# Attention part of the mixer regrouped by block pairs on PE, ScalarE and VectorE, and the two retention read-out semaphores merged into one

A Trainium2 kernel in raw Bass, reviewed for correctness before it was run.

## The reference

~~~python
import jax, jax.numpy as jnp
from jax import lax
import numpy as np
D_MODEL = 1024
BATCH = 1
SEQ = 2048
DEPTH = 1
HEAD_DIM = 64
ATT_Q_HEADS = 6
ATT_KV_HEADS = 2
ATT_GROUP = ATT_Q_HEADS // ATT_KV_HEADS
RET_HEADS = 6
POOL_WIDTH = D_MODEL - (ATT_Q_HEADS + RET_HEADS) * HEAD_DIM
POOL_WINDOWS = (2, 4, 8, 16)
POOL_GROUPS = len(POOL_WINDOWS)
POOL_GROUP_WIDTH = POOL_WIDTH // POOL_GROUPS
WINDOW = 128
BLOCK = 128
RET_CHUNK = 128
N_BUCKETS = 32
MAX_DISTANCE = 128
D_FF = 4 * D_MODEL
RMS_EPS = 1e-6
ROPE_BASE = 10000.0
NEG_INF = -1e30
ATT_Q_W = ATT_Q_HEADS * HEAD_DIM
ATT_KV_W = ATT_KV_HEADS * HEAD_DIM
RET_W = RET_HEADS * HEAD_DIM
IN_SIZES = (ATT_Q_W, ATT_KV_W, ATT_KV_W, RET_W, RET_W, RET_W, RET_W, POOL_WIDTH)
IN_WIDTH = sum(IN_SIZES)
SPLIT_POINTS = tuple(int(v) for v in np.cumsum(IN_SIZES)[:-1])
MIX_WIDTH = ATT_Q_W + RET_W + POOL_WIDTH
kernel_name = "hybrid_swa_retention_pool_block"
def rms_norm(x, g):
    xf = x.astype(jnp.float32)
    y = xf * lax.rsqrt(jnp.mean(xf * xf, axis=-1, keepdims=True) + RMS_EPS)
    return (y * g.astype(jnp.float32)).astype(x.dtype)
def t5_bucket(dist):
    max_exact = N_BUCKETS // 2
    n = np.maximum(dist, 0)
    large = max_exact + (np.log(np.maximum(n, 1) / max_exact)
                         / np.log(MAX_DISTANCE / max_exact)
                         * (N_BUCKETS - max_exact)).astype(np.int64)
    large = np.minimum(large, N_BUCKETS - 1)
    return np.where(n < max_exact, n, large).astype(np.int32)
def sliding_window_attention(q, k, v, sinks, rel_bias):
    B, S = q.shape[0], q.shape[1]
    N = S // BLOCK
    qb = q.reshape(B, N, BLOCK, ATT_KV_HEADS, ATT_GROUP, HEAD_DIM)
    kb = k.reshape(B, N, BLOCK, ATT_KV_HEADS, HEAD_DIM)
    vb = v.reshape(B, N, BLOCK, ATT_KV_HEADS, HEAD_DIM)
    def with_prev(t):
        prev = jnp.pad(t, ((0, 0), (1, 0), (0, 0), (0, 0), (0, 0)))[:, :-1]
        return jnp.concatenate([prev, t], axis=2)
    kk, vv = with_prev(kb), with_prev(vb)
    i = np.arange(BLOCK)[:, None]
    j = np.arange(2 * BLOCK)[None, :]
    dist = BLOCK + i - j
    band = (dist >= 0) & (dist < WINDOW)
    in_cur = j >= BLOCK
    blk = jnp.arange(N)[:, None, None]
    valid = jnp.asarray(band)[None] & ((blk > 0) | jnp.asarray(in_cur)[None])
    bias = rel_bias.astype(jnp.float32)[t5_bucket(dist)]
    bias = jnp.transpose(bias, (2, 0, 1)).reshape(ATT_KV_HEADS, ATT_GROUP, BLOCK, 2 * BLOCK)
    scores = jnp.einsum('bnihgd,bnjhd->bnhgij', qb, kk).astype(jnp.float32)
    scores = scores * (HEAD_DIM ** -0.5) + bias
    scores = jnp.where(valid[None, :, None, None], scores, NEG_INF)
    sink = sinks.astype(jnp.float32).reshape(ATT_KV_HEADS, ATT_GROUP)[None, None, :, :, None]
    m = jnp.maximum(scores.max(axis=-1), sink)
    p = jnp.exp(scores - m[..., None])
    denom = p.sum(axis=-1) + jnp.exp(sink - m)
    o = jnp.einsum('bnhgij,bnjhd->bnihgd', p, vv.astype(jnp.float32))
    o = o / jnp.transpose(denom, (0, 1, 4, 2, 3))[..., None]
    return o.reshape(B, S, ATT_Q_W).astype(q.dtype)
def rotary(x, pos):
    inv = 1.0 / (ROPE_BASE ** jnp.linspace(0.0, 1.0, HEAD_DIM // 2, dtype=jnp.float32))
    ang = pos.astype(jnp.float32)[:, None] * inv[None, :]
    cos = jnp.cos(ang)[None, :, None, :]
    sin = jnp.sin(ang)[None, :, None, :]
    xf = x.astype(jnp.float32).reshape(x.shape[:-1] + (HEAD_DIM // 2, 2))
    x1, x2 = xf[..., 0], xf[..., 1]
    return jnp.stack([x1 * cos - x2 * sin, x1 * sin + x2 * cos], axis=-1).reshape(x.shape)
def retention(q, k, v, g):
    B, S = q.shape[0], q.shape[1]
    C = RET_CHUNK
    N = S // C
    H, d = RET_HEADS, HEAD_DIM
    pos = jnp.arange(S)
    qf = rotary(q, pos)
    kf = rotary(k, pos) * (d ** -0.5)
    vf = v.astype(jnp.float32)
    lg = jnp.log(1.0 - 2.0 ** (-5.0 - jnp.arange(H, dtype=jnp.float32)))
    idx = jnp.arange(C, dtype=jnp.float32)
    diff = idx[:, None] - idx[None, :]
    dmask = jnp.where(diff >= 0, jnp.exp(lg[:, None, None] * jnp.maximum(diff, 0.0)), 0.0)
    qc = qf.reshape(B, N, C, H, d)
    kc = kf.reshape(B, N, C, H, d)
    vc = vf.reshape(B, N, C, H, d)
    inner = jnp.einsum('bnihd,bnjhd->bnhij', qc, kc) * dmask
    inner = jnp.einsum('bnhij,bnjhe->bnihe', inner, vc)
    zeta = jnp.exp(lg[:, None] * (C - 1.0 - idx)[None, :])
    U = jnp.einsum('bnjhd,bnjhe,hj->nbhde', kc, vc, zeta)
    g_chunk = jnp.exp(lg * C)[None, :, None, None]
    def step(R, u):
        return R * g_chunk + u, R
    _, R_prev = lax.scan(step, jnp.zeros((B, H, d, d), jnp.float32), U)
    xi = jnp.exp(lg[None, :] * (idx[:, None] + 1.0))
    cross = jnp.einsum('bnihd,nbhde->bnihe', qc, R_prev) * xi[None, None, :, :, None]
    o = inner + cross
    o = o * lax.rsqrt(jnp.mean(o * o, axis=-1, keepdims=True) + RMS_EPS)
    o = o.reshape(B, S, H, d)
    out = jax.nn.silu(g.astype(jnp.float32)) * o
    return out.reshape(B, S, RET_W).astype(q.dtype)
def pool_mixer(u, pool_w, pool_scale):
    B, S = u.shape[0], u.shape[1]
    uf = u.astype(jnp.float32)
    csp = jnp.pad(jnp.cumsum(uf, axis=1), ((0, 0), (1, 0), (0, 0)))
    t = jnp.arange(S)
    groups = []
    for gi, w in enumerate(POOL_WINDOWS):
        sl = slice(gi * POOL_GROUP_WIDTH, (gi + 1) * POOL_GROUP_WIDTH)
        lo = jnp.maximum(t + 1 - w, 0)
        win_sum = csp[:, 1:, sl] - csp[:, lo, sl]
        cnt = (t + 1 - lo).astype(jnp.float32)[None, :, None]
        groups.append(win_sum / cnt - uf[..., sl])
    pooled = jnp.stack(groups, axis=2)
    mixed = jnp.einsum('bsgc,gcd->bsgd', pooled, pool_w.astype(jnp.float32))
    mixed = mixed.reshape(B, S, POOL_WIDTH) * pool_scale.astype(jnp.float32)
    return mixed.astype(u.dtype)
def mixer_sublayer(x, norm_g, w_in, sinks, rel_bias, pool_w, pool_scale, w_out):
    B, S = x.shape[0], x.shape[1]
    h = rms_norm(x, norm_g)
    z = h @ w_in
    qa, ka, va, qr, kr, vr, gr, up = jnp.split(z, SPLIT_POINTS, axis=-1)
    ya = sliding_window_attention(
        qa.reshape(B, S, ATT_Q_HEADS, HEAD_DIM),
        ka.reshape(B, S, ATT_KV_HEADS, HEAD_DIM),
        va.reshape(B, S, ATT_KV_HEADS, HEAD_DIM), sinks, rel_bias)
    yr = retention(qr.reshape(B, S, RET_HEADS, HEAD_DIM),
                   kr.reshape(B, S, RET_HEADS, HEAD_DIM),
                   vr.reshape(B, S, RET_HEADS, HEAD_DIM),
                   gr.reshape(B, S, RET_HEADS, HEAD_DIM))
    yp = pool_mixer(up, pool_w, pool_scale)
    y = jnp.concatenate([ya, yr, yp], axis=-1)
    return x + y @ w_out
def mlp_sublayer(x, norm_g, w_up, w_down):
    h = rms_norm(x, norm_g)
    return x + jnp.square(jax.nn.relu(h @ w_up)) @ w_down
def setup_inputs(seed: int = 0) -> dict:
    key = jax.random.key(seed)
    ks = jax.random.split(key, 12)
    f32 = jnp.float32
    nrm = lambda k, s: jax.random.normal(k, s, dtype=f32)
    return {
        "x": nrm(ks[0], (BATCH, SEQ, D_MODEL)),
        "attn_norm_g": 1.0 + 0.1 * nrm(ks[1], (DEPTH, D_MODEL)),
        "w_in": nrm(ks[2], (DEPTH, D_MODEL, IN_WIDTH)) * D_MODEL ** -0.5,
        "attn_sinks": 0.5 * nrm(ks[3], (DEPTH, ATT_Q_HEADS)),
        "rel_bias": 0.5 * nrm(ks[4], (N_BUCKETS, ATT_Q_HEADS)),
        "pool_w": nrm(ks[5], (DEPTH, POOL_GROUPS, POOL_GROUP_WIDTH, POOL_GROUP_WIDTH)) * POOL_GROUP_WIDTH ** -0.5,
        "pool_scale": 1.0 + 0.1 * nrm(ks[6], (DEPTH, POOL_WIDTH)),
        "w_out": nrm(ks[7], (DEPTH, MIX_WIDTH, D_MODEL)) * MIX_WIDTH ** -0.5,
        "mlp_norm_g": 1.0 + 0.1 * nrm(ks[8], (DEPTH, D_MODEL)),
        "w_up": nrm(ks[9], (DEPTH, D_MODEL, D_FF)) * D_MODEL ** -0.5,
        "w_down": nrm(ks[10], (DEPTH, D_FF, D_MODEL)) * D_FF ** -0.5,
        "final_norm_g": 1.0 + 0.1 * nrm(ks[11], (D_MODEL,)),
    }
def reference(x, attn_norm_g, w_in, attn_sinks, rel_bias, pool_w, pool_scale, w_out,
              mlp_norm_g, w_up, w_down, final_norm_g):
    for layer in range(DEPTH):
        x = mixer_sublayer(x, attn_norm_g[layer], w_in[layer], attn_sinks[layer], rel_bias,
                           pool_w[layer], pool_scale[layer], w_out[layer])
        x = mlp_sublayer(x, mlp_norm_g[layer], w_up[layer], w_down[layer])
    return rms_norm(x, final_norm_g)
_drawn_inputs = setup_inputs
def setup_inputs(seed=0):
    import zlib
    import numpy as np
    out = dict(_drawn_inputs(seed))
    spreads = {}
    factors = {'attn_sinks': 8.0}
    for name, (base, spread) in spreads.items():
        noise = np.random.default_rng([zlib.crc32(name.encode()), seed]).standard_normal(out[name].shape)
        drawn = base * np.exp(spread * noise) if base else spread * noise
        out[name] = __import__('jax').numpy.asarray(drawn.astype(out[name].dtype))
    for name, factor in factors.items():
        out[name] = (out[name] * factor).astype(out[name].dtype)
    return out
~~~

## The kernel before

This version passed the check below.

Parts that the change does not touch are left out, as marked.

~~~python
from contextlib import ExitStack
import numpy as np
import concourse.bass as bass
from concourse import mybir
P = 128
D = 1024
SEQ = 2048
HEAD = 64
NQH, NKV, NRET = 6, 2, 6
GROUP = NQH // NKV
POOLW = 256
WINDOWS = (2, 4, 8, 16)
FF = 4 * D
EPS = 1e-6
NEG = -1e30
NBUCKET = 32
MAXDIST = 128
SCALE = HEAD ** -0.5
C = D // P
QT = 512
NQ = SEQ // QT
NB = QT // P
PASS = 1024
NPASS = SEQ // PASS
HALF = PASS // 2
TB = HALF // P
NPAIR = FF // (2 * P)
PAIRS = NPASS * NPAIR
NK = 7
GP = 4
NGRP = NPASS * (NPAIR // GP)
STEPS = NK * NGRP
RAW = 3
BASE = 1152
KEEP = 4960
RING = 6
STAGE = 3
NU = 27
TABW = 2 * NB * HEAD + 32
PADW = 16
F32 = mybir.dt.float32
F32R = mybir.dt.float32r
ALU = mybir.AluOpType
ACT = mybir.ActivationFunctionType
AX = mybir.AxisListType.X
CST = {}
# ... lines 47 to 51 left out
CSTW = _at
T_GROUP, T_UP1, T_OA, T_OR, NT = 6, 18, 19, 27, 35
GSTEPS = C * (T_UP1 - T_GROUP) // 8
WARM = 16
C_ORDER = (5, 6, 7, 0, 1, 2, 3, 4)
X_PARTS = ((5, 6), (6, 8), (0, 2), (2, 5))
SCALED = (3, 5, T_UP1)
# ... lines 59 to 64 left out
SLOT = 3 * [0, 1, 2, 3, 4, 5] + [1, 0, 2, 3, 4, 5, 1, 2, 3]
# ... lines 66 to 82 left out
def build(nc, x, xt, wmix, wup, wdn, cst, tab, onehot, gmix, gmlp, gfin, sinks, rel_bias, pool_w, pool_scale, out):
    x2_dram = nc.dram_tensor("x2_dram", (SEQ, D), F32).ap()
    u_dram = nc.dram_tensor("u_dram", (NPASS, NK, NPAIR // GP, P, GP, HALF), F32).ap()
    rows_dram = nc.dram_tensor("bias_rows_dram", (NQH, P * 384), F32).ap()
    with ExitStack() as ctx:
# ... lines 88 to 91 left out
        def ps(name):
            return ctx.enter_context(nc.psum_tensor(name, [P, 512], F32))
        def sem(name):
            return ctx.enter_context(nc.semaphore(name))
        arena = ctx.enter_context(nc.sbuf_tensor("arena", [P, 228192 // 4], F32))
# ... lines 97 to 131 left out
        R = work("R", 91904, [P, 3 * P])
# ... lines 133 to 169 left out
        XN_AT = (0, 4096, 8192, 196608, 217088)
# ... lines 171 to 249 left out
        kz_done = Events(sem("kz_done"), 4)
        qktr_done = Events(sem("qktr_done"), 8)
        qkT_evac = Events(sem("qkT_evac"), 8)
        rs_done = Events(sem("rs_done"), 8)
        pm_done = Events(sem("pm_done"), 8)
        ro_done = Events(sem("ro_done"), 4)
        ru_done = Events(sem("ru_done"), 4)
        rg_done = Events(sem("rg_done"), 4)
        R_done = Events(sem("R_done"), 8)
        osb_done = Events(sem("osb_done"), 4)
        sqr_done = Events(sem("sqr_done"), 4)
        th_done = Events(sem("th_done"), 4)
        ss6_done = Events(sem("ss6_done"), 4)
        v6_done = Events(sem("v6_done"), 8)
        r6_done = Events(sem("r6_done"), 4)
        s6_done = Events(sem("s6_done"), 4)
        gate_done = Events(sem("gate_done"), 4)
        gated_done = Events(sem("gated_done"), 8)
        ytr_done = Events(sem("ytr_done"), 4)
        yRhi_done = Events(sem("yRhi_done"), 4)
# ... lines 270 to 315 left out
        SLICE = (1, 2, 3, 0)
# ... lines 317 to 319 left out
        H_FROM = (A11, A12, A21, A22, None, A12, A11, A21)
        H_SLOT = (0, 1, 2, 3, 4, 5, 6, 6)
        HX_SLOT = (0, 1, 2, 3, 4, 0, 1, 2), (2, 2, 2, 2, 2, 2, 2, 2)
        HI_SEQ = (0, 1, 7, 3, 4, 2, 5, 6), (0, 1, 3, 7, 4, 2, 5, 6)
        V_NAMES = (("lo0", "lo1", "lo7", "lo3", "S1", "S2", "S4", "S3", "lo4", "lo2", "lo5", "lo6"),
                   ("S1", "lo0", "lo1", "lo3", "lo7", "S2", "S4", "S3", "lo4", "lo2", "lo5", "lo6"))
        V_SEQ = [[(n, b) for n in names for b in range(TB)] for names in V_NAMES]
# ... lines 327 to 372 left out
        D_FROM = (B11, B21, B22, B21, B11, B22, B12)
        E_FROM = {0: B12, 4: B12, 6: B22}
        E_STEPS = [s for s in range(STEPS) if s // GP % NK in E_FROM]
        DSUM_STEPS = [s for s in range(STEPS) if s // GP % NK in (0, 2, 3, 4, 6)]
# ... lines 377 to 647 left out
        def _(pool):
# ... lines 649 to 695 left out
            def kz_of(q, b):
                pool.wait_ge(qk_done.sem, qk_done.now(q, b))
                pool.wait_ge(ru_done.sem, ru_done.before(q, b))
                pool.tensor_tensor(kz_view(b).rearrange("p (h d) -> p h d", h=6),
                                   zt[:, b, 384:768].rearrange("p (h d) -> p h d", h=6),
# ... lines 701 to 771 left out
                pool.tensor_tensor(var[:, c], var[:, c], ssum2[:, 0:1], ALU.add).then_inc(var3_done, 1)
                pool.wait_ge(var3_done, n + 2)
                pool.tensor_tensor(rstd[:, c], var[:, c], mhalf[:, 0:1], ALU.pow).then_inc(rstd3_done, 1)
            for n in range(4 * TB - 1):
                inv_rms3(n)
            inv_rms3_last(4 * TB - 1)
        @block.scalar
        def _(act):
            for e in (sq_done, rb_done, xhi_done, whi_done, z_evac, v_evac, exp_done, yAhi_done, qkT_evac,
                      osb_done, sqr_done, th_done, yRhi_done, yPhi_done, sq2_done, *x2_stored):
                act.sem_inc(e.sem, e.primed)
            def split_hi(q, u):
                act.wait_ge(st_full[u % STAGE].sem, st_full[u % STAGE].now(q, u // STAGE))
                same, owner = slot_owner(u)
                if same:
                    if released_half_way(owner):
                        act.wait_ge(half_tile_done.sem, half_tile_done.now(q, (owner - 6) // 4))
                    else:
                        act.wait_ge(tile_done.sem, tile_done.now(q, last_tile_of_unit(owner)))
                    act.wait_ge(wlo_done.sem, wlo_done.now(q, owner))
                else:
                    act.wait_ge(tile_done.sem, tile_done.before(q, last_tile_of_unit(owner)))
                act.activation(ring_hi[:, SLOT[u % NU], :], stage[:, u % STAGE, :], ACT.Copy).then_inc(whi_done.sem, 1)
            def square_x(q, b):
                act.wait_ge(xq_full[b].sem, xq_full[b].now(q, 0))
                if b:
                    act.wait_ge(sq_done.sem, sq_done.now(q, b - 1))
                else:
                    act.wait_ge(sq2_done.sem, sq2_done.before(q, NB - 1))
                act.activation(junk[:, :], xq[:, b, :], ACT.Square, scale=D ** -0.5, accum_out=ssum[:, b:b + 1]).then_inc(sq_done.sem, 1)
            def square_x2(q, b):
                act.wait_ge(x2_evac.sem, x2_evac.now(q, 8 + 2 * b + 1))
                if b == 0:
                    act.wait_ge(sq_done.sem, sq_done.now(q, NB - 1))
                else:
                    act.wait_ge(sq2_done.sem, sq2_done.now(q, b - 1))
                act.activation(junk[:, :], xq[:, b, :], ACT.Square, scale=D ** -0.5,
                               accum_out=ssum2[:, bass.ds(q * NB + b, 1)]).then_inc(sq2_done.sem, 1)
                act.wait_ge(sq2_done.sem, sq2_done.now(q, b))
                act.dma_start(x2_dram[bass.ds(q * QT + b * P, P), :], xq[:, b, :]).then_inc(x2_stored[b].sem, 16)
            def x_hi(q, i, ahead):
                c = C_ORDER[i]
# ... lines 814 to 817 left out
                else:
                    act.wait_ge(s_gain, 16)
                act.activation(hT_hi[:, c, :], xT[:, c, :], ACT.Copy, scale=gcol[:, c:c + 1]).then_inc(xhi_done.sem, 1)
            def rb_copy(q):
                act.wait_ge(rbmm_done.sem, rbmm_done.now(q, 0))
                ev, k = evac_of(T_UP1)
                act.wait_ge(ev.sem, ev.before(q, k))
                act.activation(rb[:, :], T1[:, :], ACT.Copy).then_inc(rb_done.sem, 1)
            def evac_T(q, t):
                act.wait_ge(tile_done.sem, tile_done.now(q, t))
                if t < 3:
                    dst = qT[:, t, :]
                else:
                    act.wait_ge(mix_done.sem, mix_done.before(q, 1))
                    dst = vT[:, :]
                act.activation(dst, dense[t % 3][:, :], ACT.Copy).then_inc(z_evac.sem, 1)
            def evac_v(q):
                act.wait_ge(vtr_done.sem, vtr_done.now(q, 0))
                act.wait_ge(carried.sem, carried.now(q, 1))
                for b in range(NB):
                    act.wait_ge(rstd_done.sem, rstd_done.now(q, b))
                    act.activation(vtok[:, b + 1, :], T0[:, b * P:(b + 1) * P], ACT.Copy, scale=rstd[:, b:b + 1]).then_inc(v_evac.sem, 1)
            def evac_G(q, t):
                act.wait_ge(tile_done.sem, tile_done.now(q, T_GROUP + t))
                g, b = divmod(t, NB)
                act.wait_ge(rstd_done.sem, rstd_done.now(q, b))
                act.activation(zt[:, b, 512 * g:512 * g + 512], dense[(T_GROUP + t) % 3][:, :],
                               ACT.Copy, scale=rstd[:, b:b + 1]).then_inc(z_evac.sem, 1)
            def exps(q, i):
                b, g = i // 2, i % 2
                k = i % 2
                act.wait_ge(nmax_done.sem, nmax_done.now(q, i))
                for h in range(3):
                    act.activation(score_buf(b)[:, k, 256 * h:256 * h + P], score_buf(b)[:, k, 256 * h:256 * h + P], ACT.Exp,
                                   bias=nmax[:, k, h:h + 1], accum_out=rsum[:, k, h:h + 1]).then_inc(exp_done.sem, 1)
                act.wait_ge(sde_done.sem, sde_done.now(q, i))
                act.activation(ses[:, k, :], sde[:, k, :], ACT.Exp).then_inc(exp_done.sem, 1)
            def yA_high(q, b):
                act.wait_ge(o_done.sem, o_done.now(q, b))
                if b == 0:
                    act.wait_ge(tile_done.sem, tile_done.before(q, T_OR - 1))
                act.activation(yA_hi[:, :, b * P:(b + 1) * P],
                               OB[:, 0:384].rearrange("p (c t) -> p c t", c=3), ACT.Copy).then_inc(yAhi_done.sem, 1)
            def evac_qkT(q, b):
                for k in range(2):
                    act.wait_ge(qktr_done.sem, qktr_done.now(q, 2 * b + k))
                    if k == 0:
# ... lines 865 to 868 left out
                        else:
                            act.wait_ge(ro_done.sem, ro_done.now(q, b - 2))
                    act.activation(qkT[b % 2][:, 384 * k:384 * k + 384], (T0, T1)[k][:, 0:384], ACT.Copy).then_inc(qkT_evac.sem, 1)
            def tanh_of(q, b):
                evacuated(act, q, T_GROUP + 8 + b)
                if b < 2:
                    act.wait_ge(gate_done.sem, gate_done.before(q, b + 2))
                else:
                    act.wait_ge(gate_done.sem, gate_done.now(q, b - 2))
                act.activation(thb[:, b % 2, :], gate_view(b), ACT.Tanh, scale=0.5).then_inc(th_done.sem, 1)
            def ret_out(q, b):
                act.wait_ge(ro_done.sem, ro_done.now(q, b))
                act.wait_ge(qktr_done.sem, qktr_done.now(q, 2 * b + 1))
                act.activation(osb_view(b), OB[:, 0:384], ACT.Copy).then_inc(osb_done.sem, 1)
                if b:
                    act.wait_ge(ss6_done.sem, ss6_done.now(q, b - 1))
                else:
                    act.wait_ge(o_done.sem, o_done.now(q, 3))
                act.activation(sq, OB[:, 0:384], ACT.Square).then_inc(sqr_done.sem, 1)
            def yR_high(q, b):
                act.wait_ge(ytr_done.sem, ytr_done.now(q, b))
                act.activation(hT_hi[:, 0:3, b * P:(b + 1) * P], T0[:, 0:384].rearrange("p (c t) -> p c t", c=3),
                               ACT.Copy).then_inc(yRhi_done.sem, 1)
            def yP_high(q, cc):
                act.wait_ge(mix_done.sem, mix_done.now(q, cc))
                act.activation(hT_hi[:, 3 + cc, :], T1[:, :], ACT.Copy, scale=pscale[:, cc:cc + 1]).then_inc(yPhi_done.sem, 1)
            def h_evac(p, i):
                half, b = i // TB, i % TB
                for j in range(2):
# ... lines 898 to 901 left out
                    dst = hraw[:, SLICE[b], ((A11, A12), (A21, A22))[half][j], :]
                    act.activation(dst, bank[5 + (n + 1) % 3][:, :], ACT.Copy).then_inc(h_evac_done, 1)
            def w_high(n, k):
                if direct(n):
# ... lines 906 to 912 left out
                elif k > 1 or n == 1:
                    act.wait_ge(tile_done.sem, tile_done.now(NQ - 1, NT - 1))
                act.activation(w_hi[w_slot(n, k)][:, :, :].rearrange("p c n -> p (c n)"), w_source(n, k), ACT.Copy).then_inc(w_hi_done, 1)
            def h_high(p, k):
                for b in range(TB):
# ... lines 918 to 927 left out
                    act.activation(h_hi[H_SLOT[k]][:, :, cols_of(b)], h_source(k, b).rearrange("p (c t) -> p c t", c=4),
                                   ACT.Copy).then_inc(h_hi_done, 1)
            def chain_out(n, i):
                act.wait_ge(prod_done, product_at(n, 2 * i))
# ... lines 932 to 939 left out
                else:
                    if last > 0:
                        act.wait_ge(c_done, c_at(last, 3))
                    dst = t4
                act.activation(dst[:, :], bank[n % 2][:, :], ACT.Copy).then_inc(t_done, 1)
            def relu_square(n, i):
                v = (ua[n % 2][:, :], ur[:, 0, :])[i]
                act.wait_ge(c_done, c_at(n, (0, 3)[i]))
                act.activation(v, v, ACT.Relu).then_inc(r_done, 1)
                act.wait_ge(r_done, r_at(n, 2 * i))
                act.activation(v, v, ACT.Square).then_inc(r_done, 1)
            def relu_22(n):
                act.wait_ge(prod_done, product_at(n, 6))
                act.wait_ge(ur_stored, 16 * n)
                act.activation(ur[:, 2, :], bank[n % 2][:, :], ACT.Relu).then_inc(r_done, 1)
            def square_22(n):
                act.wait_ge(r_done, r_at(n, 4))
                act.activation(ur[:, 2, :], ur[:, 2, :], ACT.Square).then_inc(r_done, 1)
            def direct_relu(n, i):
                v = (ua[n % 2][:, :], ur[:, 0, :], ur[:, 3, :], ur[:, 2, :])[i]
# ... lines 960 to 969 left out
            def direct_square(n, i):
                v = (ua[n % 2][:, :], ur[:, 0, :], ur[:, 3, :], ur[:, 2, :])[i]
                act.wait_ge(r_done, r_at(n, 2 * i))
                act.activation(v, v, ACT.Square).then_inc(r_done, 1)
            def direct_out(n, i):
                direct_relu(n, i)
                direct_square(n, i)
            def mixer_act(q, last):
# ... lines 978 to 988 left out
                split_hi(q, 6)
                split_hi(q, 7)
                split_hi(q, 8)
                evac_T(q, 4)
                split_hi(q, 9)
                split_hi(q, 10)
                split_hi(q, 11)
                exps(q, 0)
                evac_v(q)
                for i in range(8):
                    if i % 2:
                        evac_G(q, 3 * (i // 2) + 1)
                    if i == 2:
                        split_hi(q, 12)
                        split_hi(q, 13)
                    if i in (2, 4, 6):
                        yA_high(q, i // 2 - 1)
                    if i == 3:
                        split_hi(q, 14)
                        split_hi(q, 15)
                    if i == 5:
                        split_hi(q, 16)
                        split_hi(q, 17)
                    if i == 7:
                        tanh_of(q, 1)
                        split_hi(q, 20)
                        split_hi(q, 21)
                    if i < 7:
                        exps(q, i + 1)
                    evac_G(q, 3 * (i // 2) + 2 * (i % 2))
                    if i == 6:
                        split_hi(q, 18)
                        split_hi(q, 19)
                        tanh_of(q, 0)
                split_hi(q, 22)
                split_hi(q, 23)
                tanh_of(q, 2)
                tanh_of(q, 3)
                yA_high(q, 3)
                evac_qkT(q, 0)
                split_hi(q, 24)
                evac_qkT(q, 1)
                ret_out(q, 0)
# ... lines 1032 to 1079 left out
            def m_high(s, part):
# ... lines 1081 to 1093 left out
                else:
                    act.wait_ge(down_done, 4 * (s - 2) + 4)
                act.activation(hi[:, cell, :], src[:, 2 * h:2 * h + 2, :], ACT.Copy).then_inc(m_hi_done, 1)
            def square_3(n):
                p, r = divmod(n, 8)
# ... lines 1099 to 1226 left out
        def _(dve):
# ... lines 1228 to 1243 left out
            def evac_scaled(q, t):
                dve.wait_ge(tile_done.sem, tile_done.now(q, t))
                dve.wait_ge(rb_done.sem, rb_done.now(q, 0))
                if t == 3:
                    dve.wait_ge(carried.sem, carried.now(q, 0))
                    dst = kT[:, P:P + QT]
                else:
                    dve.wait_ge(carried.sem, carried.now(q, 2))
                    dst = up[:, 0 if t == 5 else 1, PADW:PADW + QT]
                dve.scalar_tensor_tensor(out=dst, in0=dense[t % 3][:, :], scalar=SCALE if t == 3 else 1.0, in1=rb[:, :],
                                         op0=ALU.mult, op1=ALU.mult).then_inc(s_evac.sem, 1)
            def score_half(q, j):
                b, e = j // 2, j % 2
                src = bias0 if b == 0 else bias
                dve.wait_ge(s_done.sem, s_done.now(q, j))
                if j == 0:
                    dve.wait_ge(s_bias, 16 * NQH)
                    dve.tensor_copy(bias0[:, :, P:2 * P], bias[:, :, P:2 * P]).then_inc(carried.sem, 1)
                    dve.wait_ge(carried.sem, carried.now(q, 3))
                elif e == 0 and b >= 2:
                    dve.wait_ge(ptr_done.sem, ptr_done.now(q, 2 * (b - 2) + 1))
                keys = slice(P * e, P * e + P)
                dve.wait_ge(rstd_done.sem, rstd_done.now(q, b))
                for g in range(2):
                    dve.scalar_tensor_tensor(out=score_buf(b)[:, g, :].rearrange("p (h m) -> p h m", h=3)[:, :, keys],
                                             in0=(S0, S1)[g][:, 0:384].rearrange("p (h m) -> p h m", h=3), scalar=rstd[:, b:b + 1],
                                             in1=src[:, 3 * g:3 * g + 3, keys], op0=ALU.mult, op1=ALU.add).then_inc(sc_done.sem, 1)
            def row_stats(q, i):
                b, g, k = i // 2, i % 2, i % 2
                dve.wait_ge(sc_done.sem, sc_done.now(q, 4 * b + 3))
                s = score_buf(b)[:, k, :].rearrange("p (h m) -> p h m", h=3)
                dve.tensor_tensor(s[:, :, 0:P], s[:, :, 0:P], s[:, :, P:2 * P], ALU.max).then_inc(rowmax_done.sem, 1)
# ... lines 1276 to 1281 left out
                dve.tensor_tensor(sde[:, k, :], nmax[:, k, :], sinkb[:, 3 * g:3 * g + 3], ALU.add).then_inc(sde_done.sem, 1)
            def softmax(q, i):
                k = i % 2
                dve.wait_ge(exp_done.sem, exp_done.now(q, 4 * i + 3))
# ... lines 1286 to 1289 left out
                for h in range(3):
                    v = score_buf(i // 2)[:, k, 256 * h:256 * h + P]
                    dve.tensor_scalar(v, v, rinv[:, k, h:h + 1], None, ALU.mult).then_inc(pn_done.sem, 1)
            def evac_pt(q, i):
                k = i % 2
                dve.wait_ge(ptr_done.sem, ptr_done.now(q, i))
                if i >= 2:
                    dve.wait_ge(o_done.sem, o_done.now(q, i // 2 - 1))
                for half in range(2):
                    dve.tensor_tensor(pt[:, k, 384 * half:384 * half + 384].rearrange("p (h m) -> p h m", h=3),
                                      (T0, T1)[k][:, 0:384].rearrange("p (h m) -> p h m", h=3),
                                      window[:, half:half + 1, :].to_broadcast([P, 3, P]), ALU.mult).then_inc(pt_evac.sem, 1)
            def yA_low(q, b):
                dve.wait_ge(yAhi_done.sem, yAhi_done.now(q, b))
                dve.tensor_tensor(yA_lo[:, :, b * P:(b + 1) * P],
# ... lines 1305 to 1321 left out
            def state(q, b):
                dve.wait_ge(ru_done.sem, ru_done.now(q, b))
                dve.wait_ge(rg_done.sem, rg_done.now(q, b))
                for k in range(2):
                    a = HEAD * k
                    rv = R[a:a + HEAD, :].rearrange("p (c two d) -> p c two d", c=3, two=2)[:, :, k, :]
                    uv = S0[a:a + HEAD, 0:384].rearrange("p (c two d) -> p c two d", c=3, two=2)[:, :, k, :]
                    dve.tensor_tensor(rv, uv, rv, ALU.add).then_inc(R_done.sem, 1)
            def ret_sums(q, b):
                dve.wait_ge(sqr_done.sem, sqr_done.now(q, b))
                dve.tensor_reduce(ss6[:, :], sq.rearrange("p (h d) -> p h d", h=6), AX, ALU.add).then_inc(ss6_done.sem, 1)
            def gate_of(q, b):
                dve.wait_ge(th_done.sem, th_done.now(q, b))
                dve.scalar_tensor_tensor(out=gate_view(b), in0=thb[:, b % 2, :], scalar=1.0, in1=gate_view(b),
                                         op0=ALU.add, op1=ALU.mult).then_inc(gate_done.sem, 1)
            def ret_ya(q, b):
                dve.wait_ge(osb_done.sem, osb_done.now(q, b))
                dve.wait_ge(gate_done.sem, gate_done.now(q, b))
                dve.tensor_tensor(osb_view(b), osb_view(b), gate_view(b), ALU.mult).then_inc(gated_done.sem, 1)
            def ret_y(q, b):
                dve.wait_ge(s6_done.sem, s6_done.now(q, b))
                dve.wait_ge(gated_done.sem, gated_done.now(q, 2 * b))
                dve.tensor_tensor(osb_view(b).rearrange("p (h d) -> p h d", h=6), osb_view(b).rearrange("p (h d) -> p h d", h=6),
                                  s6[:, :].rearrange("p (h a) -> p h a", a=1).to_broadcast([P, 6, HEAD]),
                                  ALU.mult).then_inc(gated_done.sem, 1)
            def yR_low(q, b):
                dve.wait_ge(yRhi_done.sem, yRhi_done.now(q, b))
                dve.tensor_tensor(hT_lo[:, 0:3, b * P:(b + 1) * P], T0[:, 0:384].rearrange("p (c t) -> p c t", c=3),
                                  hT_hi[:, 0:3, b * P:(b + 1) * P].bitcast(F32), ALU.subtract).then_inc(yRlo_done.sem, 1)
            def pool_first(q, cc):
                if cc == 0:
                    dve.wait_ge(tab_full.sem, tab_full.now(q, 0))
                    dve.wait_ge(mix_done.sem, mix_done.before(q, 1))
                    dve.wait_ge(vtr_done.sem, vtr_done.now(q, 0))
                else:
                    dve.wait_ge(mix_done.sem, mix_done.now(q, 0))
                for k in range(2):
# ... lines 1359 to 1364 left out
                    dve.tensor_tensor(pooled[a:a + HEAD, 0:PADW], p16[a:a + HEAD, :], up[a:a + HEAD, cc, PADW:2 * PADW],
                                       ALU.subtract).then_inc(pool16_done.sem, 1)
            def pool_rest(q, cc):
                if cc == 0:
                    dve.wait_ge(mix_done.sem, mix_done.before(q, 1))
                else:
                    dve.wait_ge(mix_done.sem, mix_done.now(q, 0))
# ... lines 1372 to 1378 left out
            def yP_low(q, cc):
                dve.wait_ge(yPhi_done.sem, yPhi_done.now(q, cc))
                dve.scalar_tensor_tensor(out=hT_lo[:, 3 + cc, :], in0=T1[:, :], scalar=pscale[:, cc:cc + 1],
                                         in1=hT_hi[:, 3 + cc, :].bitcast(F32), op0=ALU.mult, op1=ALU.subtract).then_inc(yPlo_done.sem, 1)
# ... lines 1383 to 1423 left out
            def w_low(n, k):
# ... lines 1425 to 1428 left out
                dve.tensor_tensor(w_lo[s][:, :, :].rearrange("p c n -> p (c n)"), w_source(n, k),
                                  w_hi[s][:, :, :].rearrange("p c n -> p (c n)").bitcast(F32), ALU.subtract).then_inc(w_lo_done, 1)
            def split_lo(q, u):
                dve.wait_ge(whi_done.sem, whi_done.now(q, u))
                s = SLOT[u % NU]
# ... lines 1434 to 1441 left out
            def mixer_dve(q, last):
                dve.wait_ge(o_done.sem, o_done.before(q, 3))
                dve.wait_ge(pool16_done.sem, pool16_done.before(q, 7))
                ev, k = evac_of(T_UP1)
                dve.wait_ge(ev.sem, ev.before(q, k))
                dve.wait_ge(v_evac.sem, v_evac.before(q, 3))
                dve.tensor_copy(kT[:, 0:P], kT[:, QT:QT + P]).then_inc(carried.sem, 1)
                dve.tensor_copy(vtok[:, 0, :], vtok[:, NB, :]).then_inc(carried.sem, 1)
                dve.tensor_copy(up[:, :, 0:PADW], up[:, :, QT:QT + PADW]).then_inc(carried.sem, 1)
                for u in range(3 if q else 4, 6):
                    split_lo(q, u)
                evac_scaled(q, 3)
                split_lo(q, 6)
                split_lo(q, 7)
                split_lo(q, 8)
                score_half(q, 0)
                split_lo(q, 9)
                evac_scaled(q, 5)
                split_lo(q, 10)
                score_half(q, 1)
                row_stats(q, 0)
                split_lo(q, 11)
                for i in range(8):
                    if i:
                        evac_pt(q, i - 1)
                    softmax(q, i)
                    if i in (2, 5):
                        split_lo(q, 12 if i == 2 else 16)
                        split_lo(q, 13 if i == 2 else 17)
                    if i in (2, 4, 6):
                        yA_low(q, i // 2 - 1)
                    if i < 6:
                        score_half(q, i + 2)
                    if i < 7:
                        row_stats(q, i + 1)
                    if i == 1:
                        dve.wait_ge(sc_done.sem, sc_done.now(q, 3))
                        dve.tensor_copy(bias0[:, :, 0:P], bias[:, :, 0:P]).then_inc(carried.sem, 1)
                    if i == 3:
                        split_lo(q, 14)
                        split_lo(q, 15)
                    if i == 4:
                        rot_a(q, 0)
                        rot_add(q, 0)
                    if i == 5:
                        rot_a(q, 1)
                        rot_add(q, 1)
                    if i == 6:
                        rot_a(q, 2)
                        rot_add(q, 2)
                        split_lo(q, 18)
                        split_lo(q, 19)
                    if i == 7:
                        gate_of(q, 0)
                        rot_a(q, 3)
                        rot_add(q, 3)
                        evac_pt(q, 7)
                        gate_of(q, 1)
                        split_lo(q, 20)
                        split_lo(q, 21)
                        pool_first(q, 0)
                        pool_rest(q, 0)
                split_lo(q, 22)
                split_lo(q, 23)
                gate_of(q, 2)
                gate_of(q, 3)
                evac_scaled(q, T_UP1)
                yA_low(q, 3)
                evac_x2(q, 0)
                decay_scores(q, 0)
                split_lo(q, 24)
# ... lines 1513 to 1871 left out
        def _(pe):
# ... lines 1873 to 1904 left out
            def proj_T(q, t):
# ... lines 1906 to 1917 left out
                last.then_inc(tile_done.sem, 1)
            def proj_G(q, first_step, last_step):
                for step in range(first_step, last_step):
                    t, c = divmod(step, C)
# ... lines 1922 to 1954 left out
            def out_tile_8_rest(q):
# ... lines 1956 to 1962 left out
                three(dst, pairs[1:2], first=False).then_inc(tile_done.sem, 1)
            def att_scores(q, j):
                b, e = j // 2, j % 2
                if j == 0:
                    evacuated(pe, q, 2)
                    evacuated(pe, q, 3)
                    pe.wait_ge(s_brow, NQH)
                    pe.wait_ge(R_done.sem, R_done.before(q, 7))
                    pe.wait_ge(pm_done.sem, pm_done.before(q, 7))
                else:
                    pe.wait_ge(sc_done.sem, sc_done.now(q, 2 * j - 1))
                for h in range(3):
                    for g in range(2):
# ... lines 1976 to 1978 left out
                last.then_inc(s_done.sem, 1)
            def att_transposes(q, i):
                k = i % 2
                pe.wait_ge(pn_done.sem, pn_done.now(q, 3 * i + 2))
# ... lines 1983 to 1987 left out
                    pe.wait_ge(pt_evac.sem, pt_evac.now(q, 2 * i - 3))
                for h in range(3):
                    last = pe.transpose((T0, T1)[k][:, h * P:(h + 1) * P], score_buf(i // 2)[:, k, 256 * h:256 * h + P], ident[:, :])
                last.then_inc(ptr_done.sem, 1)
            def att_out(q, b):
                pe.wait_ge(pt_evac.sem, pt_evac.now(q, 4 * b + 3))
                if b:
                    pe.wait_ge(yAlo_done.sem, yAlo_done.now(q, b - 1))
                else:
                    pe.wait_ge(sqr_done.sem, sqr_done.before(q, 3))
                    pe.wait_ge(osb_done.sem, osb_done.before(q, 3))
                    pe.wait_ge(v_evac.sem, v_evac.now(q, 3))
                for half in range(2):
                    for g in range(2):
                        a = HEAD * g
                        last = pe.matmul(OB[a:a + HEAD, 0:384], vtok[:, b + half, a:a + HEAD], pt[:, g, 384 * half:384 * half + 384],
                                         start=(half == 0), stop=(half == 1))
                last.then_inc(o_done.sem, 1)
            def qk_transposes(q, b):
                pe.wait_ge(qk_done.sem, qk_done.now(q, b))
# ... lines 2008 to 2018 left out
            def ret_scores(q, b):
# ... lines 2020 to 2023 left out
                else:
                    pe.wait_ge(sc_done.sem, sc_done.now(q, 15))
                for h in range(6):
                    a, c = HEAD * (h % 2), h // 2
                    last = pe.matmul((S0, S1)[h % 2][:, P * c:P * c + P],
                                     qkT[b % 2][a:a + HEAD, 384 + c * P:384 + (c + 1) * P], qkT[b % 2][a:a + HEAD, c * P:(c + 1) * P],
                                     start=True, stop=True)
                    if c == 2:
                        last.then_inc(rs_done.sem, 1)
            def ret_outs(q, b):
                pe.wait_ge(pm_done.sem, pm_done.now(q, 2 * b + 1))
                if b:
                    pe.wait_ge(R_done.sem, R_done.now(q, 2 * b - 1))
                    pe.wait_ge(sqr_done.sem, sqr_done.now(q, b - 1))
                else:
                    pe.wait_ge(R_done.sem, R_done.before(q, 7))
                    pe.wait_ge(yAlo_done.sem, yAlo_done.now(q, 3))
                for c in range(3):
                    for h in (2 * c, 2 * c + 1):
                        pe.matmul(OB[:, h * HEAD:(h + 1) * HEAD], Pm[:, (3 * (h % 2) + c) * P:(3 * (h % 2) + c + 1) * P],
                                         v_view(b)[:, h * HEAD:(h + 1) * HEAD], start=(h % 2 == 0), stop=False,
                                  skip_group_check=True)
                    last = pe.matmul(OB[:, c * P:(c + 1) * P], qkT[b % 2][:, c * P:(c + 1) * P], R[:, c * P:(c + 1) * P],
# ... lines 2047 to 2065 left out
                    pe.wait_ge(qkT_evac.sem, qkT_evac.now(q, 3))
                else:
                    pe.wait_ge(yPlo_done.sem, yPlo_done.now(q, 0))
                pe.matmul(T1[:, :], poolw[:, cc, :], pooled[:, :], start=True, stop=True).then_inc(mix_done.sem, 1)
            def h_transposes(p, i):
                pe.wait_ge(h_norm_done, 8 * p + i + 1)
                for j in range(2):
                    n = 16 * p + 2 * i + j
                    if n == 1:
                        pe.wait_ge(sqr_done.sem, sqr_done.now(NQ - 1, 3))
                        pe.wait_ge(osb_done.sem, osb_done.now(NQ - 1, 3))
                    elif n == 2:
                        pe.wait_ge(yRlo_done.sem, yRlo_done.now(NQ - 1, 3))
                    elif n > 2:
                        pe.wait_ge(h_evac_done, n - 2)
                    for c in range(4):
                        last = pe.transpose(bank[5 + (n + 1) % 3][:, c * P:(c + 1) * P],
                                            hx[HX_SLOT[p][i]][:, (4 * j + c) * P:(4 * j + c + 1) * P], ident[:, :])
                last.then_inc(h_tr_done, 1)
            def mixer_pe(q, closing):
# ... lines 2086 to 2090 left out
                proj_T(q, 5)
                att_scores(q, 1)
                evacuated(pe, q, 4)
                pe.wait_ge(s_brow, NQH)
                pe.wait_ge(s_ident, 16)
                pe.wait_ge(yRlo_done.sem, yRlo_done.before(q, 3))
                for b in range(NB):
                    last = pe.transpose(T0[:, b * P:(b + 1) * P], vT[:, b * P:(b + 1) * P], ident[:, :])
                last.then_inc(vtr_done.sem, 1)
                for i in range(8):
                    proj_G(q, GSTEPS * i, GSTEPS * i + GSTEPS // 2)
                    if i in (2, 4, 6):
                        att_out(q, i // 2 - 1)
                    if i < 6:
                        att_scores(q, i + 2)
                    proj_G(q, GSTEPS * i + GSTEPS // 2, GSTEPS * i + GSTEPS)
                    att_transposes(q, i)
                proj_T(q, T_UP1)
                att_out(q, 3)
                qk_transposes(q, 0)
                out_tile(q, 0)
                ret_scores(q, 0)
                qk_transposes(q, 1)
                out_tile(q, 1)
                ret_outs(q, 0)
                pool_mix(q, 0)
# ... lines 2117 to 2329 left out
def kernel(x, attn_norm_g, w_in, attn_sinks, rel_bias, pool_w, pool_scale, w_out, mlp_norm_g, w_up, w_down, final_norm_g):
# ... lines 2331 to 2346 left out
    args = [nc.dram_tensor(k, v.shape, mybir.dt.from_np(v.dtype), kind="ExternalInput").ap() for k, v in arrays.items()]
    out = nc.dram_tensor("out", (SEQ, D), F32, kind="ExternalOutput").ap()
# ... lines 2349 to 2352 left out
~~~

## The change

The attention loop of eight half-block trips becomes a loop over four 128-row blocks. Both head groups of a block go through scores, softmax, transposes and output together, between runs of three whole projection tiles. Weight splits, gate tanh, rotary and yA evacuations are placed again around the new order, and `score_half` is renamed `score_part`. `osb_done` and `sqr_done`, both raised by ScalarE in `ret_out`, become one eight-event `ret_read`: even events for the copy, odd events for the square.

~~~diff
--- before.py
+++ after.py
@@ -255,10 +255,9 @@
         ro_done = Events(sem("ro_done"), 4)
         ru_done = Events(sem("ru_done"), 4)
         rg_done = Events(sem("rg_done"), 4)
         R_done = Events(sem("R_done"), 8)
-        osb_done = Events(sem("osb_done"), 4)
-        sqr_done = Events(sem("sqr_done"), 4)
+        ret_read = Events(sem("ret_read"), 8)
         th_done = Events(sem("th_done"), 4)
         ss6_done = Events(sem("ss6_done"), 4)
         v6_done = Events(sem("v6_done"), 8)
         r6_done = Events(sem("r6_done"), 4)
@@ -777,9 +776,9 @@
             inv_rms3_last(4 * TB - 1)
         @block.scalar
         def _(act):
             for e in (sq_done, rb_done, xhi_done, whi_done, z_evac, v_evac, exp_done, yAhi_done, qkT_evac,
-                      osb_done, sqr_done, th_done, yRhi_done, yPhi_done, sq2_done, *x2_stored):
+                      ret_read, th_done, yRhi_done, yPhi_done, sq2_done, *x2_stored):
                 act.sem_inc(e.sem, e.primed)
             def split_hi(q, u):
                 act.wait_ge(st_full[u % STAGE].sem, st_full[u % STAGE].now(q, u // STAGE))
                 same, owner = slot_owner(u)
@@ -878,14 +877,14 @@
                 act.activation(thb[:, b % 2, :], gate_view(b), ACT.Tanh, scale=0.5).then_inc(th_done.sem, 1)
             def ret_out(q, b):
                 act.wait_ge(ro_done.sem, ro_done.now(q, b))
                 act.wait_ge(qktr_done.sem, qktr_done.now(q, 2 * b + 1))
-                act.activation(osb_view(b), OB[:, 0:384], ACT.Copy).then_inc(osb_done.sem, 1)
+                act.activation(osb_view(b), OB[:, 0:384], ACT.Copy).then_inc(ret_read.sem, 1)
                 if b:
                     act.wait_ge(ss6_done.sem, ss6_done.now(q, b - 1))
                 else:
                     act.wait_ge(o_done.sem, o_done.now(q, 3))
-                act.activation(sq, OB[:, 0:384], ACT.Square).then_inc(sqr_done.sem, 1)
+                act.activation(sq, OB[:, 0:384], ACT.Square).then_inc(ret_read.sem, 1)
             def yR_high(q, b):
                 act.wait_ge(ytr_done.sem, ytr_done.now(q, b))
                 act.activation(hT_hi[:, 0:3, b * P:(b + 1) * P], T0[:, 0:384].rearrange("p (c t) -> p c t", c=3),
                                ACT.Copy).then_inc(yRhi_done.sem, 1)
@@ -994,33 +993,38 @@
                 split_hi(q, 10)
                 split_hi(q, 11)
                 exps(q, 0)
                 evac_v(q)
-                for i in range(8):
-                    if i % 2:
-                        evac_G(q, 3 * (i // 2) + 1)
-                    if i == 2:
+                exps(q, 1)
+                for b in range(NB):
+                    if b == 1:
                         split_hi(q, 12)
                         split_hi(q, 13)
-                    if i in (2, 4, 6):
-                        yA_high(q, i // 2 - 1)
-                    if i == 3:
+                    if b >= 2:
+                        yA_high(q, b - 2)
+                    if b == 3:
+                        tanh_of(q, 0)
+                    if b:
+                        exps(q, 2 * b)
+                    evac_G(q, 3 * b)
+                    if b == 1:
                         split_hi(q, 14)
                         split_hi(q, 15)
-                    if i == 5:
+                    if b == 2:
                         split_hi(q, 16)
                         split_hi(q, 17)
-                    if i == 7:
+                    if b == 3:
+                        split_hi(q, 18)
+                        split_hi(q, 19)
                         tanh_of(q, 1)
+                    if b:
+                        exps(q, 2 * b + 1)
+                    evac_G(q, 3 * b + 1)
+                    if b == 3:
                         split_hi(q, 20)
                         split_hi(q, 21)
-                    if i < 7:
-                        exps(q, i + 1)
-                    evac_G(q, 3 * (i // 2) + 2 * (i % 2))
-                    if i == 6:
-                        split_hi(q, 18)
-                        split_hi(q, 19)
-                        tanh_of(q, 0)
+                    evac_G(q, 3 * b + 2)
+                yA_high(q, 2)
                 split_hi(q, 22)
                 split_hi(q, 23)
                 tanh_of(q, 2)
                 tanh_of(q, 3)
@@ -1251,9 +1255,9 @@
                     dve.wait_ge(carried.sem, carried.now(q, 2))
                     dst = up[:, 0 if t == 5 else 1, PADW:PADW + QT]
                 dve.scalar_tensor_tensor(out=dst, in0=dense[t % 3][:, :], scalar=SCALE if t == 3 else 1.0, in1=rb[:, :],
                                          op0=ALU.mult, op1=ALU.mult).then_inc(s_evac.sem, 1)
-            def score_half(q, j):
+            def score_part(q, j):
                 b, e = j // 2, j % 2
                 src = bias0 if b == 0 else bias
                 dve.wait_ge(s_done.sem, s_done.now(q, j))
                 if j == 0:
@@ -1327,16 +1331,16 @@
                     rv = R[a:a + HEAD, :].rearrange("p (c two d) -> p c two d", c=3, two=2)[:, :, k, :]
                     uv = S0[a:a + HEAD, 0:384].rearrange("p (c two d) -> p c two d", c=3, two=2)[:, :, k, :]
                     dve.tensor_tensor(rv, uv, rv, ALU.add).then_inc(R_done.sem, 1)
             def ret_sums(q, b):
-                dve.wait_ge(sqr_done.sem, sqr_done.now(q, b))
+                dve.wait_ge(ret_read.sem, ret_read.now(q, 2 * b + 1))
                 dve.tensor_reduce(ss6[:, :], sq.rearrange("p (h d) -> p h d", h=6), AX, ALU.add).then_inc(ss6_done.sem, 1)
             def gate_of(q, b):
                 dve.wait_ge(th_done.sem, th_done.now(q, b))
                 dve.scalar_tensor_tensor(out=gate_view(b), in0=thb[:, b % 2, :], scalar=1.0, in1=gate_view(b),
                                          op0=ALU.add, op1=ALU.mult).then_inc(gate_done.sem, 1)
             def ret_ya(q, b):
-                dve.wait_ge(osb_done.sem, osb_done.now(q, b))
+                dve.wait_ge(ret_read.sem, ret_read.now(q, 2 * b))
                 dve.wait_ge(gate_done.sem, gate_done.now(q, b))
                 dve.tensor_tensor(osb_view(b), osb_view(b), gate_view(b), ALU.mult).then_inc(gated_done.sem, 1)
             def ret_y(q, b):
                 dve.wait_ge(s6_done.sem, s6_done.now(q, b))
@@ -1453,55 +1457,60 @@
                 evac_scaled(q, 3)
                 split_lo(q, 6)
                 split_lo(q, 7)
                 split_lo(q, 8)
-                score_half(q, 0)
+                score_part(q, 0)
                 split_lo(q, 9)
                 evac_scaled(q, 5)
                 split_lo(q, 10)
-                score_half(q, 1)
+                score_part(q, 1)
                 row_stats(q, 0)
+                row_stats(q, 1)
                 split_lo(q, 11)
-                for i in range(8):
-                    if i:
-                        evac_pt(q, i - 1)
-                    softmax(q, i)
-                    if i in (2, 5):
-                        split_lo(q, 12 if i == 2 else 16)
-                        split_lo(q, 13 if i == 2 else 17)
-                    if i in (2, 4, 6):
-                        yA_low(q, i // 2 - 1)
-                    if i < 6:
-                        score_half(q, i + 2)
-                    if i < 7:
-                        row_stats(q, i + 1)
-                    if i == 1:
-                        dve.wait_ge(sc_done.sem, sc_done.now(q, 3))
-                        dve.tensor_copy(bias0[:, :, 0:P], bias[:, :, 0:P]).then_inc(carried.sem, 1)
-                    if i == 3:
+                softmax(q, 0)
+                softmax(q, 1)
+                dve.wait_ge(sc_done.sem, sc_done.now(q, 3))
+                dve.tensor_copy(bias0[:, :, 0:P], bias[:, :, 0:P]).then_inc(carried.sem, 1)
+                for b in range(1, NB):
+                    score_part(q, 2 * b)
+                    evac_pt(q, 2 * b - 2)
+                    evac_pt(q, 2 * b - 1)
+                    score_part(q, 2 * b + 1)
+                    if b == 1:
+                        split_lo(q, 12)
+                        split_lo(q, 13)
+                    if b >= 2:
+                        yA_low(q, b - 2)
+                    row_stats(q, 2 * b)
+                    row_stats(q, 2 * b + 1)
+                    if b == 2:
                         split_lo(q, 14)
                         split_lo(q, 15)
-                    if i == 4:
+                        split_lo(q, 16)
+                        split_lo(q, 17)
+                    softmax(q, 2 * b)
+                    softmax(q, 2 * b + 1)
+                    if b == 2:
                         rot_a(q, 0)
                         rot_add(q, 0)
-                    if i == 5:
+                    if b == 3:
                         rot_a(q, 1)
                         rot_add(q, 1)
-                    if i == 6:
+                        split_lo(q, 18)
+                        split_lo(q, 19)
+                        gate_of(q, 0)
                         rot_a(q, 2)
                         rot_add(q, 2)
-                        split_lo(q, 18)
-                        split_lo(q, 19)
-                    if i == 7:
-                        gate_of(q, 0)
                         rot_a(q, 3)
                         rot_add(q, 3)
-                        evac_pt(q, 7)
-                        gate_of(q, 1)
-                        split_lo(q, 20)
-                        split_lo(q, 21)
-                        pool_first(q, 0)
-                        pool_rest(q, 0)
+                evac_pt(q, 6)
+                evac_pt(q, 7)
+                yA_low(q, 2)
+                split_lo(q, 20)
+                split_lo(q, 21)
+                gate_of(q, 1)
+                pool_first(q, 0)
+                pool_rest(q, 0)
                 split_lo(q, 22)
                 split_lo(q, 23)
                 gate_of(q, 2)
                 gate_of(q, 3)
@@ -1993,10 +2002,10 @@
                 pe.wait_ge(pt_evac.sem, pt_evac.now(q, 4 * b + 3))
                 if b:
                     pe.wait_ge(yAlo_done.sem, yAlo_done.now(q, b - 1))
                 else:
-                    pe.wait_ge(sqr_done.sem, sqr_done.before(q, 3))
-                    pe.wait_ge(osb_done.sem, osb_done.before(q, 3))
+                    pe.wait_ge(ret_read.sem, ret_read.before(q, 7))
+                    pe.wait_ge(ret_read.sem, ret_read.before(q, 6))
                     pe.wait_ge(v_evac.sem, v_evac.now(q, 3))
                 for half in range(2):
                     for g in range(2):
                         a = HEAD * g
@@ -2033,9 +2042,9 @@
             def ret_outs(q, b):
                 pe.wait_ge(pm_done.sem, pm_done.now(q, 2 * b + 1))
                 if b:
                     pe.wait_ge(R_done.sem, R_done.now(q, 2 * b - 1))
-                    pe.wait_ge(sqr_done.sem, sqr_done.now(q, b - 1))
+                    pe.wait_ge(ret_read.sem, ret_read.now(q, 2 * b - 1))
                 else:
                     pe.wait_ge(R_done.sem, R_done.before(q, 7))
                     pe.wait_ge(yAlo_done.sem, yAlo_done.now(q, 3))
                 for c in range(3):
@@ -2071,10 +2080,10 @@
                 pe.wait_ge(h_norm_done, 8 * p + i + 1)
                 for j in range(2):
                     n = 16 * p + 2 * i + j
                     if n == 1:
-                        pe.wait_ge(sqr_done.sem, sqr_done.now(NQ - 1, 3))
-                        pe.wait_ge(osb_done.sem, osb_done.now(NQ - 1, 3))
+                        pe.wait_ge(ret_read.sem, ret_read.now(NQ - 1, 7))
+                        pe.wait_ge(ret_read.sem, ret_read.now(NQ - 1, 6))
                     elif n == 2:
                         pe.wait_ge(yRlo_done.sem, yRlo_done.now(NQ - 1, 3))
                     elif n > 2:
                         pe.wait_ge(h_evac_done, n - 2)
@@ -2096,16 +2105,18 @@
                 pe.wait_ge(yRlo_done.sem, yRlo_done.before(q, 3))
                 for b in range(NB):
                     last = pe.transpose(T0[:, b * P:(b + 1) * P], vT[:, b * P:(b + 1) * P], ident[:, :])
                 last.then_inc(vtr_done.sem, 1)
-                for i in range(8):
-                    proj_G(q, GSTEPS * i, GSTEPS * i + GSTEPS // 2)
-                    if i in (2, 4, 6):
-                        att_out(q, i // 2 - 1)
-                    if i < 6:
-                        att_scores(q, i + 2)
-                    proj_G(q, GSTEPS * i + GSTEPS // 2, GSTEPS * i + GSTEPS)
-                    att_transposes(q, i)
+                for b in range(NB):
+                    proj_G(q, 2 * GSTEPS * b, 2 * GSTEPS * b + 2 * GSTEPS)
+                    if b < NB - 1:
+                        att_scores(q, 2 * b + 2)
+                    att_transposes(q, 2 * b)
+                    att_transposes(q, 2 * b + 1)
+                    if b:
+                        att_out(q, b - 1)
+                    if b < NB - 1:
+                        att_scores(q, 2 * b + 3)
                 proj_T(q, T_UP1)
                 att_out(q, 3)
                 qk_transposes(q, 0)
                 out_tile(q, 0)
~~~

## The check

The check is the build for the chip, then a run in the instruction-level simulator with its race detector on. The run must end, and the outputs must be finite and agree with the reference within bounds. The ways it can end:

A. it passes
B. a data race: two accesses to the same memory (SBUF, PSUM or DRAM) that nothing orders, a PSUM bank conflict among them
C. a semaphore race: a wait that different increments can meet, or an increment or clear that is not ordered with a wait and can change what the wait sees
D. deadlock or hang: instructions wait on each other for ever, whether the build finds the cycle, the simulator stops, or the run times out
E. NaN or inf turns up in an output or on the way
F. wrong values: finite, but they differ from the reference by more than the check allows
G. a read of memory that was never written or still holds another tile's data, or an access out of bounds
H. the build refuses the kernel: no space, an operand or instruction that the hardware rules do not allow, or a check of the builder such as low-precision accumulation
I. the chip stops the program with an error

## The review, before the run

`Events` numbers increments by order, so each producer must keep its sequence.

**Counts, safe**
- ScalarE runs `exps` 0 to 7, `evac_G` 0 to 11, `split_hi` 12 to 23, `yA_high` 0 to 3 and `tanh_of` 0 to 3, each once and ascending.
- VectorE keeps `score_part`, `row_stats`, `softmax` and `evac_pt` 0 to 7, `split_lo` 9 to 24, rotary and gates 0 to 3. The bias0 copy is still the fifth `carried`.
- `proj_G` now gets 24 steps per block, which is 3 tiles of 8; four blocks give 96 steps, 12 tiles.

**`ret_read`, safe.** ScalarE alone raises it, copy then square, so block b owns events 2b and 2b+1. `ret_ya` waits for 2b, `ret_sums` for 2b+1, and `ret_outs(b)` for 2b-1, the square of b-1. `before(q, 7)` covers both old waits, and the event is in ScalarE's priming list.

**PSUM, safe**
- S0/S1: `att_scores(j)` waits for `sc_done.now(q, 2 * j - 1)`, the second read by part j-1.
- T0/T1: `att_transposes(i)` waits for `pt_evac.now(q, 2 * i - 3)`, the end of `evac_pt(i-2)`.
- OB: `att_out(b)` waits for yA_low(b-1), which follows yA_high(b-1). This matters because the Trainium skill's PSUM page says two engines on one bank and quadrant collide even when both read.
- dense: tile t needs `evac_G(t-3)`, always in the previous block trip.

**SBUF reuse, safe**
- pt: `evac_pt(i)` waits for `o_done` of block i//2-1, and PE issues that `att_out` without needing the new pt.
- Score buffers: block b≥2 waits for `ptr_done` 2(b-2)+1 before its first write.
- nmax, sde, rsum and rinv are indexed by i%2. `row_stats(2b)` follows `softmax(2b-2)` and `softmax(2b-1)`, which waited for every exp of the earlier pair.
- bias0 is rewritten after `sc_done.now(q, 3)`, both parts of block 0.

**Deadlock, traced**
- Block 0 on PE: tiles 0–2, scores 2, transposes 0 and 1, scores 3. Scores 3 needs part 2, which VectorE does before `evac_pt(0)`.
- Block 1: units 12 and 13 need half of tile 3. ScalarE splits them after `evac_G(2)`, VectorE after part 3. Tile 4 can then run. Transposes 3 need `exps(3)`, behind units 14 and 15, which need tile 3 and stage slots freed by `split_lo` 11 and 12. No cycle.
- Block 2: tile 8 needs units 14–17. Units 16 and 17 need half of tile 7 and slots freed by `split_lo` 13 and 14. VectorE reaches 14 after `row_stats(5)`, whose scores 5 came from PE block 1. ScalarE reaches 16 after `exps(4)` and tile 6. No cycle.
- Block 3: `exps(7)` follows units 18 and 19 (tile 7, slots of 15 and 16). Unit 21 needs `split_lo(18)`, which follows `softmax(7)` and rotary 1. `evac_pt(6)` needs `att_out(2)`, which needs only `evac_pt(5)` and `yA_low(1)`. `att_out(3)` then gets `evac_pt(7)` and `yA_low(2)`.
- `tanh_of(0)` needs tile 8, evacuated in block 2; `tanh_of(1)` follows `evac_G(9)`. `tanh_of(3)` needs `gate_of(1)`, ahead of `split_lo(22)`.

**Rotary.** `rot_a(0)` follows `softmax(5)`, hence tile 6 is evacuated; `rot_a(1)` to `rot_a(3)` follow `softmax(7)`, hence tile 9. Their inputs, tiles b and 4+b, are ready even if the omitted bodies rely on program order.

**Least trusted.** `tanh_of(q, 0)` and `tanh_of(q, 1)` move ahead of `exps(6)` and `exps(7)`; formerly both followed all exps. They guard `thb` only by `gate_done` and the tile's evacuation. Were `thb` laid over a score buffer or qT, the lost implied order would be a race. The visible code waits explicitly where buffers seem to be shared (`qktr_done` for osb, `o_done.now(q, 3)` for sq, `vtr_done` in `pool_first`), so `thb` reads as its own memory. A leftover use of an old name in omitted lines would stop the build; none is visible.

**Numerics.** The arithmetic, masks and per-element order are unchanged.

A 0.79, B 0.08, C 0.02, D 0.06, E 0.01, F 0.02, G 0.01, H 0.01, I 0.00
Forecast: A

## The result

The version passed the check. It also gave the right result on a Trainium2 chip.

## Why

The kernel ended, raised no race and gave the right values in the simulator, and gave the right result on the chip. No reduced variants were run, so the reasons below come from the code. Every slip named is not run.

**`ret_read`.** ScalarE alone raises it, once for the copy and once for the Square in each `ret_out`. Block b therefore owns events 2b and 2b+1, and the higher count includes the lower.
- `ret_outs(b)` waits for `ret_read.now(q, 2 * b - 1)`, the Square of block b-1. That is the last ScalarE read of OB before PE overwrites it. An index of 2b-2 would cover only the copy, and this wait would no longer keep PE from writing OB under the Square.
- An index of 2b would hang. On PE the wait stands ahead of the matmuls of `ret_outs(b)`. On ScalarE the event comes from `ret_out(b)`, which first waits for `ro_done` of that same `ret_outs(b)`.
- `ret_sums` uses 2b+1. With 2b it would read `sq` while the Square could still be writing it.

**Scores ahead of the next tiles.** PE issues `att_scores(q, 2 * b + 3)` at the end of a trip. Trip 0 thus issues scores 3 before trip 1 runs tiles 3, 4 and 5 (2 × 12 = 24 steps a trip, 8 steps a tile). On VectorE `score_part(3)` stands before `split_lo(12)` and `split_lo(13)`. By the grouping of four units per 512 columns, tile 4 uses units 10 to 13. Suppose scores 3 stood behind trip 1's `proj_G`. PE would hold tile 4 for units behind `score_part(3)`, and `score_part(3)` would wait for scores 3 behind tile 4.

**OB and the yA chain.** On PE in trip 2, `att_out(1)` stands before `att_scores(7)`. On VectorE, `yA_low(0)` is in the trip b = 2, and `score_part(7)` is in the trip b = 3. So `att_out(1)` gets `yAlo_done` before VectorE has to wait for scores 7. One block later, `yA_low(0)` would stand behind `evac_pt(4)`, which waits for the `o_done` of `att_out(1)`, and behind `score_part(7)`, and the two engines would wait on each other.

**`yA_high(2)` after the loop.** On PE in trip 3, `att_transposes(7)` stands before `att_out(2)`. The transposes need `softmax(7)`, which needs `exps(7)`. ScalarE issues `exps(7)` inside the loop and `yA_high(q, 2)` after it. Put before `exps(7)`, `yA_high(2)` would wait for an `o_done` that cannot come until `exps(7)` has run.

**Buffers with two slots.** `pt` has one slot per head group. `evac_pt(i)` waits for `o_done.now(q, i // 2 - 1)`, so `evac_pt(6)` follows `att_out(2)`. T0 and T1 are guarded by `pt_evac.now(q, 2 * i - 3)`, the second half of `evac_pt(i-2)`. `row_stats(2)` rewrites slot 0 of `nmax` and `sde` only after `softmax(0)` and `softmax(1)`, each of which waits for `exp_done.now(q, 4 * i + 3)`. Had `row_stats(2)` been hoisted above `softmax(0)`, its wait for `sc_done.now(q, 4 * b + 3)`, raised by `score_part(3)` later on the same engine, could not have been met, and VectorE would have hung.

**Counts.** Each `Events` number depends on production order. `exps` 0 to 7, `evac_G` 0 to 11, `split_hi` 12 to 23 and `evac_pt` 0 to 7 each occur once, ascending. The bias0 copy stays the fifth `carried`. One swapped pair would leave totals intact while releasing a wait on the wrong data.

**Not settled.** The runs do not show which of these waits was ever the last to be met, so they do not rank their importance. That `thb` shares no memory with anything the later exps use rests on the absence of a reported race. A gain in speed is not shown.

## On a chip

A simulator pass leaves open how overlaps fall at the chip's own timing. Two engines meeting in one PSUM bank and quadrant, a conflict that the check counts as a data race, raise an error and can spoil data, by the Trainium skill's "PSUM — Partial Sum Buffer". This version's right result on the chip found no such trouble in that run. That the banks S0, S1, T0, T1 and OB are handed over by semaphore rests on the code.

## The review in hindsight

The review forecast A and was right. What decided it was the block-by-block trace: "Scores 3 needs part 2, which VectorE does before `evac_pt(0)`", and then units 12 to 19 and 21 followed through stage slots and tiles, together with the mapping of the old waits of `ret_ya`, `ret_sums` and `ret_outs` onto an event 2b or 2b+1 of `ret_read`.

One step stayed softer than the rest. For the earlier `tanh_of`, "so `thb` reads as its own memory" infers a layout from the style of other waits instead of closing it with a line. The review said so itself and put the doubt into B. The run reported no race.

The trace was also thin on the yA chain. It names `att_out(2)` needing `yA_low(1)`, but does not set `yA_low(0)` against `evac_pt(4)` and `score_part(7)`, nor say why `yA_high(2)` must follow `exps(7)`. Both hold by code order, so the forecast did not suffer.

## What to carry to other kernels

When two semaphores of one engine become one, write down which event each old wait meant, and check that the merged index is the last read or write that must be over, neither one earlier nor one later. When a loop shared by several in-order engines is regrouped, list each engine's new order and check for every wait that its producer does not stand behind something that needs the waiter. Count that every numbered event is still produced once and in ascending order, and recheck two-slot buffers where two steps now run back to back.
